# A change to a kernel

A Trainium2 kernel in raw Bass. Each change is traced through the code before it is run; then its result is given, and at the end why.

## The inputs

From the reference program:

~~~python
D_MODEL = 1024
BATCH = 1
SEQ = 256
DEPTH = 1
D_MIX = D_MODEL
D_S5 = D_MIX // 2
S5_GROUP = 16
N_S5_GROUPS = D_S5 // S5_GROUP
S5_STATE = 64
D_GDN = D_MIX - D_S5
GDN_HEAD_DIM = 128
N_GDN_HEADS = D_GDN // GDN_HEAD_DIM
CONV_WIDTH = 4
CHUNK = 64
D_IN = D_S5 + 4 * D_GDN + 2 * N_GDN_HEADS
N_EXPERT_GROUPS = 4
EXPERTS_PER_GROUP = 8
N_EXPERTS = N_EXPERT_GROUPS * EXPERTS_PER_GROUP
TOP_K_IN_GROUP = 2
D_EXPERT = D_MODEL // 4
N_MOD = 6
EPS = 1e-6
DEPTH_2 = 4
N_MIXERS = 3
N_A = (DEPTH_2 + 2) // 3
N_B = (DEPTH_2 + 1) // 3
N_C = DEPTH_2 // 3
D_FF = 2816
NEG_INF = -1e30
HEADS_A = 16
HEAD_DIM_A = D_MODEL // HEADS_A
LEFT_CHUNKS = 8
BAND = (LEFT_CHUNKS + 1) * CHUNK
REL_CLIP = 128
GMLP_CHUNK = 128
D_GATE = D_MODEL
GMLP_GROUPS = 8
GMLP_GROUP_DIM = D_GATE // GMLP_GROUPS
HEADS_C = 8
HEAD_DIM_C = D_MODEL // (2 * HEADS_C)
Q_BLOCK = 128
_drawn_inputs = setup_inputs
def setup_inputs(seed=0):
    out = dict(first_inputs(seed))
    for name, value in second_inputs(seed + 1).items():
        if name != "x":
            out[name + "_2"] = value
    return out
def setup_inputs(seed=0):
    import zlib
    import numpy as np
    out = dict(_drawn_inputs(seed))
    spreads = {}
    factors = {'norm1_g': 3.311,
     'lam_re': 64.0,
     's5_b_re': 4.045,
     's5_b_im': 2.887,
     's5_c_re': 3.217,
     's5_c_im': 3.653,
     'b_glu': 41.285,
     'gdn_norm_g': 3.7,
     'b_ln_g_2': 3.595,
     'b_ln_b_2': 3.162,
     'c_lambda_2': 2.888,
     'norm2_g': 5.974}
    for name, (base, spread) in spreads.items():
        noise = np.random.default_rng([zlib.crc32(name.encode()), seed]).standard_normal(out[name].shape)
        drawn = base * np.exp(spread * noise) if base else spread * noise
        out[name] = jnp.asarray(drawn.astype(out[name].dtype))
    for name, factor in factors.items():
        out[name] = (out[name] * factor).astype(out[name].dtype)
    return out
~~~

## The kernel

This version passes the check below. Parts that the changes do not touch are left out, as marked.

~~~python
import math
from contextlib import ExitStack
import numpy as np
import concourse.bass as bass
from concourse import mybir
F32 = mybir.dt.float32
F32R = mybir.dt.float32r
I32 = mybir.dt.int32
ALU = mybir.AluOpType
ACT = mybir.ActivationFunctionType
AX = mybir.AxisListType.X
P = 128
D = 1024
T = 256
KD = D // P
# ... lines 16 to 18 left out
N_GROUPS = 4
PER_GROUP = 8
D_FF = 2816
HID = 256
FF_STEPS = D_FF // HID
# ... lines 24 to 35 left out
COLS = {}
def _cols(spec):
    at = 0
# ... lines 39 to 75 left out
        self.at = [0, 0, 0]
    def add(self, name, *counts):
        self.base[name] = tuple(self.at)
        self.at = [a + n for a, n in zip(self.at, counts)]
# ... lines 80 to 90 left out
PASSES = []
# ... lines 92 to 96 left out
N_PASS = len(PASSES)
N_BLOCKS = 5
SLABS = []
# ... lines 100 to 104 left out
SLAB_OF = {(e, part): i for i, (e, part, _, _) in enumerate(SLABS)}
N_SLABS = len(SLABS)
FF_PASSES = [(0, 0), (1, 0), (0, 1), (1, 1)] + [(i, t) for i in range(2, FF_STEPS - 2) for t in range(2)] \
    + [(i, t) for t in range(2) for i in (FF_STEPS - 2, FF_STEPS - 1)]
FF_N = len(FF_PASSES)
LAST0, LAST1 = FF_N - 3, FF_N - 1
# ... lines 111 to 116 stand in the diff
FF_SPLIT[2], FF_SPLIT[3] = [6], [7]
for _i in range(2, FF_STEPS - 2):
    FF_SPLIT[2 * _i] = [3 * _i + 2, 3 * _i + 3]
    FF_SPLIT[2 * _i + 1] = [3 * _i + 4]
FF_SPLIT[LAST0 - 2].append(3 * FF_STEPS - 3)
FF_SPLIT[LAST0 - 1] = [3 * FF_STEPS - 2, 3 * FF_STEPS - 4]
FF_SPLIT[LAST0] = [3 * FF_STEPS - 1]
# ... lines 124 to 126 left out
for _l in range(LAYERS):
    _body = [j for n in range(FF_N) for j in FF_SPLIT[n]]
# ... lines 129 to 165 left out
def build(nc, a, out):
    ctx = ExitStack()
    sems = {}
    def S(name):
        if name not in sems:
            sems[name] = ctx.enter_context(nc.semaphore(name))
        return sems[name]
    def sb(name, shape, dt=F32):
        return ctx.enter_context(nc.sbuf_tensor(name, shape, dt))
    with ctx:
        raw, raw_r = [], []
        for s in range(3):
            raw_at = (nc.sbuf_base + 31) // 32 * 32
            raw.append(sb(f"raw{s}", [P, 2048]))
            raw_r.append(nc.alloc_sbuf_tensor_at(f"raw{s}_r", [P, 2048], F32R, offset=raw_at))
        raw0_r, raw1_r, raw2_r = raw_r
        whi = [sb(f"whi{s}", [P, 2048], F32R) for s in range(3)]
        wlo = [sb(f"wlo{s}", [P, 2048], F32R) for s in range(2)]
        wlo2_at = (nc.sbuf_base + 31) // 32 * 32
        wlo.append(sb("wlo2", [P, 2048], F32R))
# ... lines 186 to 194 stand in the diff
        gain_row = sb("gain_row", [P, D])[:]
        scratch = sb("scratch", [P, 4096])
        junk = scratch[:, 0:1024]
        rows = scratch[:, 1024:3072].rearrange("p (s n) -> p s n", s=2)
        sil = scratch[:, 3072:3584]
        h_raw = scratch[:, 3584:4096]
        mats = sb("mats", [P, len(MATS), P])
        cols = sb("cols", [P, NCOLS])
        modc = sb("modc", [P, 4, KD])
        first = sb("first", [P, PER_GROUP + N_GROUPS + N_GROUPS * N_GROUPS])
        small = sb("small", [P, 640])
        half = sb("half", [P, 8])
# ... lines 207 to 221 left out
        psum = ctx.enter_context(nc.psum_tensor("psum", [P, 8, 512], F32))
        acc = psum[:, 0:4, :]
# ... lines 224 to 226 left out
        def col(name, k=0, n=1):
            at = COLS[name][0] + k
# ... lines 229 to 231 left out
        ident = mat("ident")
# ... lines 233 to 244 left out
        def split_hi(act, s, n):
# ... lines 246 to 248 left out
            act.activation(whi[s][:], raw[s][:], ACT.Copy).then_inc(hi_ready[s], 1)
        def split_lo(dve, s, n):
            dve.wait_ge(hi_ready[s], n + 1)
            dve.tensor_tensor(wlo[s][:], raw[s][:], whi[s][:].bitcast(F32), ALU.subtract).then_inc(lo_ready[s], 1)
        places = [(whi[s][:], raw_r[s][:], raw[s][:]) for s in range(3)] + [
            (wlo[0][:], wlo[2][:], wlo2_f[:]),
            (wlo[1][:], place4_lo[:], arena[:, 12288:14336]), (place5_hi[:], place5_lo[:], arena[:, 10240:12288]),
            (place6_hi[:], place6_lo[:], arena[:, 6144:8192]), (place7_hi[:], place7_lo[:], arena[:, 2048:4096])]
        moe_places = places[:4] + [(wlo[1][:], raw3_r[:], raw3),
                                   (act_hi[:].rearrange("p k t -> p (k t)"), act_lo[:].rearrange("p k t -> p (k t)"), act_lo_f[:])]
        slab_loaded = [S(f"slab_loaded{r}") for r in range(8)]
        def place_of(s):
            return (moe_places if STREAM[s][0] == "moe" else places)[PLACE[s]]
        def slab_free(eng, s):
            name, j = STREAM[s]
            if name == "moe":
                e, part = SLABS[j][:2]
                last = max(n for n, p in enumerate(PASSES) if p[0] == e) + 1
            elif name in FFS:
                part = j % 3
                last = pass_no(FFS.index(name), FF_PASSES.index((j // 3, 1))) + 1
# ... lines 270 to 273 left out
            eng.wait_ge(S(("half_used", "pass_gu", "pass_down")[part]), last)
        split_count = [0, 0]
        def slab_hi(act, name, j):
            s = AT[name, j]
            assert s == split_count[0]
            split_count[0] += 1
            hi, _, loaded = place_of(s)
            act.wait_ge(slab_loaded[PLACE[s]], 32 * (USE[s] + 1))
            act.activation(hi, loaded, ACT.Copy).then_inc(S("slab_hi"), 1)
        def slab_lo(dve, name, j):
            s = AT[name, j]
            assert s == split_count[1]
            split_count[1] += 1
            hi, lo, loaded = place_of(s)
            dve.wait_ge(S("slab_hi"), s + 1)
            dve.tensor_tensor(lo, loaded, hi.bitcast(F32), ALU.subtract).then_inc(S("slab_lo"), 1)
        def head_of(name):
            return FF_HEAD if name in FFS else (0, 1, 2, 3)
        def slab_ready(pe, name, j):
            pe.wait_ge(S("slab_lo"), AT[name, j] + 1)
        def slab_views(s, k):
            return (whi[s][:].rearrange("p (k n) -> p k n", k=k), wlo[s][:].rearrange("p (k n) -> p k n", k=k))
        def three(pe, out_ap, lhs, rhs, first, last):
            pe.matmul(out_ap, lhs[0], rhs[0], start=first, stop=False)
            pe.matmul(out_ap, lhs[0], rhs[1], start=False, stop=False)
            return pe.matmul(out_ap, lhs[1], rhs[0], start=False, stop=last)
        def proj_t(pe, views, bank, act0=None, act_k=KD, m0=0):
            hi, lo = views
            for m in range(2):
                for k in range(act_k):
                    if act0 is not None and m == 0 and k % 2 == 0:
                        pe.wait_ge(S("act_lo"), act0 + 2 + k // 2 + 1)
# ... lines 306 to 317 left out
        def proj_n(pe, views, out_of, first_done=None, act0=None, part_of=quarter_of, tiles=(0, 1)):
            hi, lo = views
            for t in tiles:
                for k in range(KD):
                    if act0 is not None and part_of(t, k):
                        pe.wait_ge(S("act_lo"), act0 + part_of(t, k))
# ... lines 324 to 403 left out
        def turn_hi_act(act, n, t):
            for h in range(2):
                act.wait_ge(S("transposed"), 2 * N_PIECES + 4 * (n - 2) + 2 * t + h + 1)
                act.activation(turn_part(act_hi, t, h), th_view(psum[:, 2 * t + h, :]), ACT.Copy).then_inc(S("act_hi"), 1)
        def turn_lo_dve(dve, n, t):
            for h in range(2):
                dve.wait_ge(S("act_hi"), act_before(turn_act_index(n)) + 2 * t + h + 1)
                dve.tensor_tensor(turn_part(act_lo, t, h), th_view(psum[:, 2 * t + h, :]), turn_part(act_hi, t, h).bitcast(F32), ALU.subtract)\
                   .then_inc(S("act_lo"), 1)
# ... lines 413 to 432 left out
        def pre_dve(dve):
            for q, piece in enumerate(PIECES):
                dve.wait_ge(S("act_hi"), q + 1)
                dve.tensor_tensor(act_piece(act_lo, piece), act_piece(act_f, piece), act_piece(act_hi, piece).bitcast(F32), ALU.subtract)\
                   .then_inc(S("act_lo"), 1)
        def pre_mod_act(act, n, n_act, n_f, scales, shifts):
# ... lines 439 to 448 left out
            for q, piece in enumerate(PIECES):
# ... lines 450 to 453 left out
                act.activation(act_piece(act_hi, piece), act_piece(act_f, piece), ACT.Copy).then_inc(S("act_hi"), 1)
# ... lines 455 to 462 left out
        def split_dve(dve, n_act):
            for q in range(4):
                dve.wait_ge(S("act_hi"), act_before(n_act) + q + 1)
                dve.tensor_tensor(act_lo[:, 2 * q:2 * q + 2, :], act_f[:, 2 * q:2 * q + 2, :],
                                  act_hi[:, 2 * q:2 * q + 2, :].bitcast(F32), ALU.subtract).then_inc(S("act_lo"), 1)
        def split_act(act, n_act, n_f):
            for q in range(4):
                act.wait_ge(S("act_f"), 8 * n_f + 2 * q + 2)
                act.activation(act_hi[:, 2 * q:2 * q + 2, :], act_f[:, 2 * q:2 * q + 2, :], ACT.Copy)\
                   .then_inc(S("act_hi"), 1)
# ... lines 473 to 489 left out
        def y_wait(eng, n, t, h):
            l, part = divmod(n, 3)
            if part == 1 and t:
                eng.wait_ge(S("mix_used"), mix_uses(l, n_mix(l) + 2 * h + 1))
            elif part == 1:
                eng.wait_ge(S("y_ready"), 2 + 2 * n + h + 1)
            elif h:
                eng.wait_ge(S("pass_down"), pass_no(2 * l + part // 2, LAST1 if t else LAST0) + 1)
            else:
                eng.wait_ge(S("y_ready"), 2 + 2 * n + t + 1)
# ... lines 500 to 517 left out
        def post_gain(dve, n, t, h):
# ... lines 519 to 524 left out
            dve.tensor_tensor(xn(t)[:, hs], acc[:, 2 * t + h, :], rows[:, row % 2, hs], ALU.mult).then_inc(S("y_gained"), 1)
        def post_x(dve, n, t):
            dve.wait_ge(S("y_gained"), 2 * NT * n + 2 * t + 2)
            dve.wait_ge(S("post_rstd"), NT * n + t + 1)
            for h in range(2):
                hs = slice(h * HALF, (h + 1) * HALF)
# ... lines 531 to 534 left out
                post_pool(pool, n, 1.0 if n % 3 == 1 else 0.5, (t,))
                if n < 3 * LAYERS - 1:
                    pre_pool(pool, n + 3, (t,))
        lg = arena[:, 0:72].rearrange("p (t n) -> p t n", t=NT)
        sel4 = arena[:, 256:320].rearrange("p (t e g) -> p t e g", t=NT, e=PER_GROUP)
# ... lines 540 to 582 stand in the diff
        def ff_next(f):
            return f"mix{f // 2}" if f % 2 == 0 else FFS[f + 1] if f + 1 < len(FFS) else None
        def ff_pe(pe, f):
            for n in range(FF_N):
                ff_up(pe, f, n, 0)
                if n == 0 and f and f % 2 == 0:
                    ff_down(pe, f - 1, LAST1)
                elif n == LAST0 + 1:
                    ff_down(pe, f, LAST0)
                elif n not in (0, 2):
                    ff_turn(pe, f, n - 1)
                ff_up(pe, f, n, 1)
                if n == LAST1 and ff_next(f):
                    turn_pe(pe, ff_norm(f) + 1, 0)
                if n not in (0, 2, LAST0 + 1):
                    ff_down(pe, f, n - 1)
                if n in (1, LAST0, LAST1):
                    ff_turn(pe, f, n)
# ... lines 601 to 616 stand in the diff
            for j in FF_HEAD[2 + f % 2:]:
                slab_hi(act, name, j)
# ... lines 619 to 663 stand in the diff
            n_in, n_out = ff_norm(f), ff_norm(f) + 1
            if f % 2 == 0:
                for j in FF_HEAD[2:]:
                    slab_lo(dve, name, j)
                if f:
                    post_gain(dve, n_in - 3, 1, 0)
                    post_gain(dve, n_in - 3, 1, 1)
                    post_x(dve, n_in - 3, 1)
# ... lines 672 to 710 stand in the diff
            for j in which or range(2):
                if name:
                    split_hi(act, *slab_at(name, j))
        def head_dve(dve, name, *which):
# ... lines 715 to 729 left out
        def cols_pe(pe, name, n0, n1, evac0, act0):
            def one(i, s, act0=None):
                pe.wait_ge(lo_ready[s], i + (PLAN.base[name][s] + 1))
                pe.wait_ge(S("proj_evac"), i * 2 + (evac0 + s - 1))
                proj_t(pe, slab_views(s, KD), 4 + s, act0=act0).then_inc(slab_used[s], 1)
# ... lines 735 to 765 left out
        def wo_pe(pe, l):
            for t in range(NT):
                for j in range(4):
# ... lines 769 to 774 left out
                    elif j % 2:
                        last.then_inc(S("y_ready"), 1)
# ... lines 777 to 813 left out
        at = [64]
# ... lines 815 to 836 left out
        def ada_load(sp, j):
# ... lines 838 to 844 left out
            sp.dma_start(ada_tiles[b].rearrange("p (k n) -> p k n", k=KD), col_slab(a["w_ada"], 256 * j)).then_inc(S(f"ada_loaded{b}"), 16)
# ... lines 846 to 858 left out
        def ada_dve(dve, done, j):
            dve.wait_ge(S("ada_used"), j + 1)
            sem = S("proj_evac" if j < ADA_FIRST else "ada_evac")
            part, c = divmod(j, D // 256)
# ... lines 863 to 866 left out
            else:
                if part < 2:
                    dve.tensor_tensor(diag[:], ada_bank(j).rearrange("p (k n) -> p k n", k=2), rep(ident, 2), ALU.mult).then_inc(sem, 1)
                else:
                    r = slice(32 * c, 32 * c + 32)
                    picked = diag[r].rearrange("p t n -> p (t n)").rearrange("p (k i) -> p k i", k=KD)
                    dve.tensor_tensor(picked, ada_bank(j)[r].rearrange("p (i k) -> p k i", k=KD),
                                      ident[r, r].unsqueeze(1).to_broadcast([32, KD, 32]), ALU.mult).then_inc(sem, 1)
# ... lines 875 to 893 left out
        def s5_param_act(act):
            act.wait_ge(S("cols_loaded"), 16)
            act.activation(c_act, col("c", 0, KD), ACT.Silu).then_inc(S("s5_act"), 1)
            act.activation(step_s, col("log_step", 0, 16), ACT.Exp).then_inc(S("s5_act"), 1)
            act.wait_ge(S("s5_dve"), S5_DVE["s5_lr"][0])
            act.activation(rad_s, lr_s, ACT.Exp).then_inc(S("s5_act"), 1)
# ... lines 900 to 902 left out
        def s5_param_dve(dve, done):
# ... lines 904 to 921 left out
            for lv in range(1, 8):
# ... lines 923 to 926 left out
                dve.tensor_tensor(b_re, pw_a, pw_b, ALU.subtract).then_inc(S("s5_dve"), 1)
# ... lines 928 to 945 left out
        def table_part(eng, done, lv, im, at0, sem):
# ... lines 947 to 952 left out
            eng.tensor_tensor((e_im if im else e_re)[:, :, dst], m1, m2, ALU.add if im else ALU.subtract).then_inc(sem, 1)
# ... lines 954 to 972 left out
        def s5_c_dve(dve, done):
# ... lines 974 to 979 left out
            dve.scalar_tensor_tensor(cx_nim, cx_nim, -1.0, m1, ALU.mult, ALU.subtract).then_inc(S("s5_dve"), 1)
        def s5_carry_pool(pool, done):
            for gg in range(CS5):
                js = slice(gg, S5_TILES, 4)
# ... lines 984 to 989 left out
                pool.tensor_tensor(carry_im[:, js], carry_im[:, js], pw_b[:, js], ALU.add).then_inc(S("s5_pool"), 1)
# ... lines 991 to 1089 left out
        def s5_dve(dve, done):
            dve.wait_ge(S("s5_pool"), S5_POOL["table"][6])
            for g, (c, gg) in enumerate(S5_GROUPS):
# ... lines 1093 to 1097 left out
                js = slice(gg, S5_TILES, 4)
# ... lines 1099 to 1189 left out
        def gdn_pe(pe):
# ... lines 1191 to 1210 left out
            for bank, rhs in ((2, kb), (4, qn)):
                for e in range(TH):
                    ts = slice((e % 2) * P, (e % 2 + 1) * P)
# ... lines 1214 to 1284 left out
        def gdn_act(act):
            for i in range(3):
                act.wait_ge(S("convolved"), 2 * i + 2)
                act.activation(qkv[i], qkv[i], ACT.Silu).then_inc(S("qkv"), 1)
# ... lines 1289 to 1292 left out
            act.activation(e_s, e_s, ACT.Exp, scale=-1.0).then_inc(S("gdn_act"), 1)
            act.activation(bg_s, bg_s, ACT.Exp, scale=-1.0).then_inc(S("gdn_act"), 1)
            act.activation(ea_s, col("a_log", 0, TH), ACT.Exp).then_inc(S("gdn_act"), 1)
# ... lines 1296 to 1300 left out
            act.activation(eg, banks(4), ACT.Exp).then_inc(S("gdn_act"), 1)
            act.wait_ge(S("gc"), 1)
            act.activation(egc_s, gc_s, ACT.Exp).then_inc(S("gdn_act"), 1)
            act.wait_ge(S("tail"), 1)
            act.activation(tail_s, tail_s, ACT.Exp).then_inc(S("gdn_act"), 1)
            act.wait_ge(S("diff"), 1)
            act.activation(diff, diff, ACT.Exp).then_inc(S("gdn_act"), 1)
            head_act(act, "w_out")
            act.wait_ge(S("gdn_pe"), GDN_PE["kc"][0])
            act.activation(nkc, psum[:, 0, :], ACT.Copy, scale=-1.0).then_inc(S("gdn_act"), 1)
            act.wait_ge(S("gdn_pe"), GDN_PE["v_new"][0])
            act.activation(vn0, psum[:, 1, :], ACT.Copy).then_inc(S("gdn_act"), 1)
            act.wait_ge(S("gdn_pe"), GDN_PE["state"][0])
            act.activation(s1, psum[:, 6, :], ACT.Copy).then_inc(S("gdn_act"), 1)
            act.wait_ge(S("gdn_pe"), GDN_PE["v_new"][1])
            act.activation(vn1, psum[:, 7, :], ACT.Copy).then_inc(S("gdn_act"), 1)
            act.wait_ge(S("gdn_pe"), GDN_PE["gdn_o"][0])
            act.activation(o_sq, banks(2), ACT.Square).then_inc(S("gdn_act"), 1)
            act.activation(o_f, banks(2), ACT.Copy).then_inc(S("gdn_act"), 1)
            act.wait_ge(S("head_sums"), 2)
            act.activation(o_r, psum[:, 4, 0:TH], ACT.Sqrt, bias=eps_col, scale=1.0 / DK).then_inc(S("head_root"), 1)
        def gdn_dve(dve, done):
# ... lines 1323 to 1357 left out
            dve.tensor_tensor(tail_s, last_g, gc_s.rearrange("p (h t) -> p h t", h=HEADS)[:, :, 0], ALU.subtract).then_inc(S("tail"), 1)
# ... lines 1359 to 1380 left out
            for lv in range(LEVELS):
# ... lines 1382 to 1385 left out
                for hf in range(2):
                    if lv:
# ... lines 1388 to 1390 left out
                        dve.tensor_tensor(mt, mt, half_blocks(psum[:, 4 + hf, :], lv, 1), ALU.subtract).then_inc(S("inv_done"), 1)
# ... lines 1392 to 1412 left out
        gexp = tiny(NT * N_GROUPS)
        geq = tiny(NT * N_GROUPS)
        gmax, gden, wmax, m1, m2, pair_e, w1, w2 = (tiny(NT) for _ in range(8))
# ... lines 1416 to 1423 left out
        flat = [ap[:].rearrange("p k t -> p (k t)") for ap in (act_f, act_hi, act_lo)]
        def block_r(b, lo):
            base = block4_r[:] if b == 4 else blocks_r[:, 2048 * b:2048 * (b + 1)]
            return base[:, 1024 * lo:1024 * (lo + 1)]
        def block_part(b, lo, half):
            return block_r(b, lo)[:, half * 512:(half + 1) * 512]
        def mod_part(q, half):
            return flat[0][:, (q % 2) * 1024 + half * 512:(q % 2) * 1024 + (half + 1) * 512]
        def mask(t, b):
            return diag[:, t, :] if b == 4 else junk[:, t * 512 + b * P:t * 512 + (b + 1) * P]
# ... lines 1434 to 1440 stand in the diff
            return psum[:, 6 * t:6 * t + 2, :]
        moe_h, moe_sil = (lambda n: pair_of(h_raw, n)), (lambda n: pair_of(sil, n))
        def first_places(eng, r):
            for w in ((0,), (1,), (2,), (0, 2), (1,), (0, 1))[r]:
                eng.wait_ge(slab_used[w], PLAN.base["end"][w])
        def router_pe(pe):
            for t in range(NT):
                for k in range(KD):
                    for q, (pt, k0, nk, _) in enumerate(PIECES):
                        if (pt, k0) == (t, k):
                            pe.wait_ge(S("act_f"), 8 * 2 + sum(p[2] for p in PIECES[:q + 1]) // 2)
# ... lines 1452 to 1482 left out
        def gate_up_pe(pe, n, half):
            e, _, _, b, first_of, last_of = PASSES[n]
            s = SLAB_OF[e, half]
            hi, lo = (ap.rearrange("p (g k n) -> p k g n", g=2, k=4) for ap in place_of(s)[:2])
            if n == first_pass(b):
                pe.wait_ge(S("moe_block_lo"), 2 * Q_OF[b] + half + 1)
            if half == 0 and n >= 2:
                pe.wait_ge(S("pass_turned_lo"), n - 1)
            if first_of:
                pe.wait_ge(S("slab_lo"), s + 1)
# ... lines 1493 to 1497 left out
            last.then_inc(S("pass_gu" if half else "half_used"), 1)
        def turn_h_pe(pe, n):
            pe.wait_ge(S("pass_h"), n + 1)
            for j in range(2):
                last = pe.transpose(gate_up(n)[:, j * P:(j + 1) * P], moe_h(n)[:, j * P:(j + 1) * P], ident)
            last.then_inc(S("pass_turned"), 1)
        def down_pe(pe, n):
            e, _, _, b, first_of, _ = PASSES[n]
            s = SLAB_OF[e, 2]
            pe.wait_ge(S("pass_turned_lo"), n + 1)
            if first_of:
                pe.wait_ge(S("slab_lo"), s + 1)
# ... lines 1510 to 1514 left out
            hi, lo = (ap.rearrange("p (j n) -> p j n", j=2) for ap in place_of(s)[:2])
            hh, hl = (pair_of(ap, n) for ap in turned_h)
            for m in range(2):
                for j in range(2):
                    js, ms = slice(j * P, (j + 1) * P), slice(m * 512, (m + 1) * 512)
                    last = three(pe, moe_acc(b)[:, m, :], (hh[:, js], hl[:, js]), (hi[:, j, ms], lo[:, j, ms]),
                                 n == first_pass(b) and j == 0, n == last_pass(b) and j == 1)
            last.then_inc(S("pass_down"), 1)
# ... lines 1523 to 1528 left out
        def moe_pe(pe):
# ... lines 1530 to 1549 left out
            pe.wait_ge(S("pass_turned_lo"), N_PASS - 1)
# ... lines 1551 to 1560 left out
        def block_hi_act(act, q):
            b = BLOCK_ORDER[q]
            for half in range(2):
                act.wait_ge(S("moe_block_f"), 2 * q + half + 1)
                act.activation(block_part(b, 0, half), mod_part(q, half), ACT.Copy).then_inc(S("moe_block_hi"), 1)
        def y_hi_act(act, b):
            act.wait_ge(S("pass_down"), last_pass(b) + 1)
# ... lines 1568 to 1576 stand in the diff
            slab_hi(act, "moe", 1)
            for n, (e, _, _, b, first_of, _) in enumerate(PASSES):
                fresh = n + 1 < N_PASS and PASSES[n + 1][4]
                for done_b in range(3):
                    if last_pass(done_b) + 2 == n:
                        y_hi_act(act, done_b)
                if fresh:
                    slab_hi(act, "moe", SLAB_OF[PASSES[n + 1][0], 0])
                if n:
                    turned_hi_act(act, n - 1)
                if fresh:
                    slab_hi(act, "moe", SLAB_OF[PASSES[n + 1][0], 1])
                if n < 4:
                    block_hi_act(act, n + 1)
                if n == 4:
                    act.wait_ge(S("moe_turned_raw"), 1)
                    act.activation(turned_r[:, 0:4 * T], banks(2, 2), ACT.Copy)
                    act.activation(turned_r[:, 4 * T:], psum[:, 4, 0:T], ACT.Copy).then_inc(S("moe_turned_masks"), 1)
# ... lines 1595 to 1615 left out
        def moe_h_dve(dve, n):
            _, _, j, b, _, _ = PASSES[n]
            dve.wait_ge(S("pass_sil"), n + 1)
            if n >= 2:
                dve.wait_ge(S("pass_turned"), n - 1)
            w = slot_w[:, b * PER_GROUP + j:b * PER_GROUP + j + 1]
            dve.scalar_tensor_tensor(moe_h(n), moe_sil(n), w, gate_up(n)[:, 256:512], ALU.mult, ALU.mult).then_inc(S("pass_h"), 1)
        def y_lo_dve(dve, b):
            dve.wait_ge(S("moe_y_hi"), b + 1)
            dve.tensor_tensor(block_r(b, 1).rearrange("p (m n) -> p m n", m=2), moe_acc(b),
                              block_r(b, 0).rearrange("p (m n) -> p m n", m=2).bitcast(F32), ALU.subtract).then_inc(S("moe_y_lo"), 1)
        def router_dve(dve, done):
# ... lines 1628 to 1638 left out
            best(gexp, N_GROUPS, gmax, geq, first[:, 4:8]).then_inc(S("moe_groups"), 1)
            dve.tensor_tensor(by(gexp, 4), by(gexp, 4), bc(gmax, 4), ALU.subtract).then_inc(S("group_diff"), 1)
# ... lines 1641 to 1659 left out
            turns = bass.AP(tensor=ranks[:].tensor, offset=ranks[:].offset + 1, ap=[ranks[:].ap[0], [2 * N_GROUPS, NT], [1, N_GROUPS], [1, N_GROUPS]])
            done(dve.tensor_tensor(keys_g.rearrange("p (t d g) -> p t d g", t=NT, d=N_GROUPS), turns,
                                   star.unsqueeze(1).unsqueeze(1).to_broadcast([P, NT, N_GROUPS, N_GROUPS]), ALU.mult))
            done(dve.reduce_sum(keys, keys_g.rearrange("p (e g) -> p e g", g=N_GROUPS), AX))
# ... lines 1664 to 1667 left out
                    last = dve.tensor_scalar(mask(t, b), slot_no[:, at0:at0 + P], keys[:, 4 * t + d:4 * t + d + 1], None, ALU.is_equal)
                last.then_inc(S("moe_mask"), 1)
            done(best(sel, PER_GROUP, m1, oh1, first[:, 0:8]))
            done(dve.scalar_tensor_tensor(sel, oh1, -3.0e38, sel, ALU.mult, ALU.add))
# ... lines 1672 to 1682 stand in the diff
            done(dve.tensor_tensor(w2, w1, pair_e, ALU.mult))
            done(dve.tensor_tensor(by(oh1, 8), by(oh1, 8), bc(w1, 8), ALU.mult))
            done(dve.tensor_tensor(by(oh2, 8), by(oh2, 8), bc(w2, 8), ALU.mult))
            dve.tensor_tensor(oh1, oh1, oh2, ALU.add).then_inc(S("moe_weights"), 1)
            block_lo_dve(dve, 0)
            slab_lo(dve, "moe", 0)
            slab_lo(dve, "moe", 1)
# ... lines 1690 to 1715 left out
        def residual_dve(dve, done):
            gate = mod[:, 2 * D:3 * D].rearrange("p (b n) -> p b n", b=2)
            for t in range(NT):
                if t:
                    dve.wait_ge(slab_used[1], PLAN.base["w_out"][1] + 2)
                else:
                    dve.wait_ge(S("y_ready"), 2)
                done(dve.tensor_tensor(xn(t).rearrange("p (b n) -> p b n", b=2), acc[:, 2 * t:2 * t + 2, :], gate, ALU.mult))
                dve.tensor_tensor(x[:, t, :], x[:, t, :], xn(t), ALU.add).then_inc(S("x_ready"), 1)
        def moe_residual_dve(dve, done):
            gate = mod[:, 5 * D:6 * D].rearrange("p (b n) -> p b n", b=2)
# ... lines 1727 to 1788 left out
        def qkv_act(act, l, j0, j1):
            name = f"mix{l}"
            for j in range(j0, j1):
                if KINDS[l] == 2 and j == 6:
                    act.wait_ge(S("lam_sum"), 1)
                    act.activation(lam_e, psum[:, 7, 0:2], ACT.Exp).then_inc(S("lam_exp"), 1)
                act.wait_ge(S("mix_used"), mix_uses(l, j))
                bank = psum[:, 4 + (j if j < 4 else j % 2), :].rearrange("p (m t) -> p m t", m=2)
                if j < 4:
                    act.activation(v_a[:, :, j * 256:(j + 1) * 256], bank, ACT.Copy).then_inc(S("proj_evac"), 1)
                elif j < 8:
                    act.activation(q_a[:, 2 * j - 8:2 * j - 6, :], bank, ACT.Copy, scale=0.125).then_inc(S("proj_evac"), 1)
                else:
                    act.activation(k_a[:, 2 * j - 16:2 * j - 14, :], bank, ACT.Copy).then_inc(S("proj_evac"), 1)
# ... lines 1803 to 1907 left out
        def att_act(act, l):
# ... lines 1909 to 1919 left out
            def read_out(g):
                act.wait_ge(S("att_o"), TURNS * n + g + 1)
                o = psum[:, 6 + g % 2, 0:T]
                if KINDS[l] == 0:
                    act.activation(act_f[:, g, :], o, ACT.Copy).then_inc(S("act_f"), 1)
# ... lines 1925 to 1931 left out
            for g in range(TURNS):
# ... lines 1933 to 1936 left out
                act.activation(pt_a, banks(4, 2)[:, 0:2 * SC], ACT.Copy).then_inc(S("pt"), 1)
# ... lines 1938 to 2076 left out
        def _(sp):
# ... lines 2078 to 2092 left out
            def ff_halves(f, j):
                i, part = divmod(j, 3)
# ... lines 2095 to 2105 left out
            def expert_halves(j):
                _, part, pos, in_group = SLABS[j]
# ... lines 2108 to 2165 left out
        def _(act):
# ... lines 2167 to 2169 left out
            for part in (2, 5):
                gate = slice(part * D, (part + 1) * D)
# ... lines 2172 to 2319 left out
    for name, part in parts.items():
# ... lines 2321 to 2345 left out
~~~

## The check

Each version is built for the chip and then run in the instruction-level simulator with its race detector on. The run must end, and the outputs must be finite and agree with the reference within bounds. A version can fail by a data race, a semaphore race, a deadlock, NaN or inf, wrong values, a read of memory that it has not written, or a refusal by the build. The simulator fills memory that was never written with NaN and refuses most reads of bytes that still belong to an earlier tile.

## Change 1, to the kernel above

~~~diff
--- before.py
+++ after.py
@@ -111,6 +111,13 @@
 FFS = [f"ff{l}{h}" for l in range(LAYERS) for h in "ab"]
 def pass_no(f, n):
     return N_PASS + FF_N * f + n
+def by_hidden(n):
+    return 2 <= FF_PASSES[n][0] < FF_STEPS - 2
+N_TILED = sum(not by_hidden(n) for n in range(FF_N))
+def turned_before(f, n):
+    return N_PASS + N_TILED * f + sum(not by_hidden(q) for q in range(n))
+def sums_before(f, n):
+    return (FF_N - N_TILED) * f + sum(by_hidden(q) for q in range(n))
 FF_HEAD = (0, 1, 3, 4)
 FF_SPLIT = {n: [] for n in range(FF_N)}
 FF_SPLIT[1] = [2, 5]
@@ -186,9 +193,11 @@
         wlo2_f = nc.alloc_sbuf_tensor_at("wlo2_f", [P, 2048], F32, offset=wlo2_at)
         x = sb("x", [P, NT, D])
         act_f = sb("act_f", [P, KD, T])
-        act_hi = sb("act_hi", [P, KD, T], F32R)
-        act_lo_at = (nc.sbuf_base + 31) // 32 * 32
-        act_lo = sb("act_lo", [P, KD, T], F32R)
+        act_at = (nc.sbuf_base + 31) // 32 * 32
+        act_both = sb("act_both", [P, 2, KD, T], F32R)
+        act_hi = nc.alloc_sbuf_tensor_at("act_hi", [P, KD, T], F32R, offset=act_at)
+        act_lo_at = act_at + 4 * KD * T
+        act_lo = nc.alloc_sbuf_tensor_at("act_lo", [P, KD, T], F32R, offset=act_lo_at)
         act_lo_f = nc.alloc_sbuf_tensor_at("act_lo_f", [P, KD * T], F32, offset=act_lo_at)
         h_hi = sb("h_hi", [P, 2, T], F32R)
         h_lo = sb("h_lo", [P, 2, T], F32R)
@@ -540,43 +549,63 @@
         turned_h = [ap[:].rearrange("p m t -> p (m t)") for ap in (h_hi, h_lo)]
         def pair_of(ap, n):
             return ap[:, (n % 2) * 256:(n % 2 + 1) * 256]
+        def ff_banks_free(pe, f, n):
+            g = pass_no(f, n)
+            if by_hidden(n) and by_hidden(n - 2):
+                pe.wait_ge(S("pass_h"), g - 1)
+            elif by_hidden(n):
+                pe.wait_ge(S("pass_turned_lo"), pass_no(f, 1 if n % 2 == 0 else 3) + 1)
+            elif n >= 4:
+                pe.wait_ge(S("pass_h"), pass_no(f, FF_N - 6 + (n - FF_N + 4) // 2) + 1)
+            else:
+                pe.wait_ge(S("pass_turned_lo"), g - 3)
         def ff_up(pe, f, n, half):
             i, t = FF_PASSES[n]
-            g = pass_no(f, n)
             if i == 0:
                 pe.wait_ge(S("act_lo"), act_before(turn_act_index(ff_norm(f))) + 2 * t + half + 1)
             if half == 0:
-                pe.wait_ge(S("pass_turned_lo"), g - 3)
+                ff_banks_free(pe, f, n)
             if t == 0:
                 slab_ready(pe, FFS[f], 3 * i + half)
             hi, lo = (ap.rearrange("p (g k n) -> p k g n", g=2, k=4) for ap in place_of(AT[FFS[f], 3 * i + half])[:2])
             for c in range(4):
                 k = 4 * half + c
-                ts = slice(t * P, (t + 1) * P)
-                last = three(pe, gate_up(g).rearrange("p (g n) -> p g n", g=2), (act_hi[:, k, ts], act_lo[:, k, ts]),
-                             (hi[:, c, :, :], lo[:, c, :, :]), k == 0, k == KD - 1)
+                if by_hidden(n):
+                    cs = slice(t * P, (t + 1) * P)
+                    for g in range(2):
+                        both = hidden_banks(n)[:, g, :, :]
+                        pe.matmul(both, hi[:, c, g, cs], act_both[:, :, k, :], start=k == 0, stop=False)
+                        last = pe.matmul(both[:, 0, :], lo[:, c, g, cs], act_hi[:, k, :], start=False, stop=k == KD - 1)
+                else:
+                    ts = slice(t * P, (t + 1) * P)
+                    last = three(pe, tiled_bank(n).rearrange("p (g n) -> p g n", g=2), (act_hi[:, k, ts], act_lo[:, k, ts]),
+                                 (hi[:, c, :, :], lo[:, c, :, :]), k == 0, k == KD - 1)
             last.then_inc(S("pass_gu" if half else "half_used"), 1)
         def ff_turn(pe, f, n):
+            if by_hidden(n):
+                return
             g = pass_no(f, n)
             pe.wait_ge(S("pass_h"), g + 1)
             for j in range(2):
-                last = pe.transpose(gate_up(g)[:, j * P:(j + 1) * P], pair_of(h_raw, g)[:, j * P:(j + 1) * P], ident)
+                last = pe.transpose(tiled_bank(n)[:, j * P:(j + 1) * P], pair_of(h_raw, g)[:, j * P:(j + 1) * P], ident)
             last.then_inc(S("pass_turned"), 1)
         def ff_down(pe, f, n):
-            i, t = FF_PASSES[n]
+            i, part = FF_PASSES[n]
             g = pass_no(f, n)
             pe.wait_ge(S("pass_turned_lo"), g + 1)
-            if t == 0:
+            if part == 0:
                 slab_ready(pe, FFS[f], 3 * i + 2)
             hi, lo = (ap.rearrange("p (j n) -> p j n", j=2) for ap in place_of(AT[FFS[f], 3 * i + 2])[:2])
             hh, hl = (pair_of(ap, g) for ap in turned_h)
-            for m in range(2):
-                for j in range(2):
-                    js, ms = slice(j * P, (j + 1) * P), slice(m * 512, (m + 1) * 512)
-                    last = three(pe, acc[:, 2 * t + m, :], (hh[:, js], hl[:, js]), (hi[:, j, ms], lo[:, j, ms]),
-                                 i == 0 and j == 0, i == FF_STEPS - 1 and j == 1)
-                if m == 0 and i == FF_STEPS - 1:
-                    last.then_inc(S("y_ready"), 1)
+            for t in range(2) if by_hidden(n) else (part,):
+                for m in range(2):
+                    for j in (part,) if by_hidden(n) else range(2):
+                        at, ms = t if by_hidden(n) else j, slice(m * 512, (m + 1) * 512)
+                        js = slice(at * P, (at + 1) * P)
+                        last = three(pe, acc[:, 2 * t + m, :], (hh[:, js], hl[:, js]), (hi[:, j, ms], lo[:, j, ms]),
+                                     i == 0 and j == 0, i == FF_STEPS - 1 and j == 1)
+                    if m == 0 and i == FF_STEPS - 1:
+                        last.then_inc(S("y_ready"), 1)
             last.then_inc(S("pass_down"), 1)
         def ff_norm(f):
             return 2 + 3 * (f // 2) + 2 * (f % 2)
@@ -601,16 +630,34 @@
                 if n == 1:
                     turn_pe(pe, ff_norm(f), 1)
                     ff_down(pe, f, 1)
-        def silu_act(act, g):
-            act.wait_ge(S("pass_gu"), g + 1)
-            if g >= 2:
-                act.wait_ge(S("pass_h"), g - 1)
-            act.activation(pair_of(sil, g), gate_up(g)[:, 0:256], ACT.Silu).then_inc(S("pass_sil"), 1)
-        def turned_hi_act(act, g):
-            act.wait_ge(S("pass_turned"), g + 1)
-            if g >= 2:
-                act.wait_ge(S("pass_down"), g - 1)
-            act.activation(pair_of(turned_h[0], g), gate_up(g)[:, 0:256], ACT.Copy).then_inc(S("pass_turned_hi"), 1)
+        def silu_act(act, n):
+            act.wait_ge(S("pass_gu"), n + 1)
+            if n >= 2:
+                act.wait_ge(S("pass_h"), n - 1)
+            act.activation(pair_of(sil, n), gate_up(n)[:, 0:256], ACT.Silu).then_inc(S("pass_sil"), 1)
+        def turned_hi_act(act, n):
+            act.wait_ge(S("pass_turned"), n + 1)
+            if n >= 2:
+                act.wait_ge(S("pass_down"), n - 1)
+            act.activation(pair_of(turned_h[0], n), gate_up(n)[:, 0:256], ACT.Copy).then_inc(S("pass_turned_hi"), 1)
+        def ff_silu_act(act, f, n):
+            g = pass_no(f, n)
+            if by_hidden(n):
+                act.wait_ge(S("pass_sum"), sums_before(f, n) + 1)
+            else:
+                act.wait_ge(S("pass_gu"), g + 1)
+            act.wait_ge(S("pass_h"), g - 1)
+            gate = hidden_banks(n)[:, 0, 0, :] if by_hidden(n) else tiled_bank(n)[:, 0:256]
+            act.activation(pair_of(sil, g), gate, ACT.Silu).then_inc(S("pass_sil"), 1)
+        def ff_hi_act(act, f, n):
+            g = pass_no(f, n)
+            if by_hidden(n):
+                act.wait_ge(S("pass_h"), g + 1)
+            else:
+                act.wait_ge(S("pass_turned"), turned_before(f, n) + 1)
+            act.wait_ge(S("pass_down"), g - 1)
+            h = pair_of(h_raw, g) if by_hidden(n) else tiled_bank(n)[:, 0:256]
+            act.activation(pair_of(turned_h[0], g), h, ACT.Copy).then_inc(S("pass_turned_hi"), 1)
         def ff_act(act, f):
             name, nxt = FFS[f], ff_next(f)
             n_in, n_out = ff_norm(f), ff_norm(f) + 1
@@ -619,45 +666,63 @@
             if f and f % 2 == 0:
                 post_act(act, n_in - 3, 1)
             slab_hi(act, name, FF_SPLIT[1][0])
-            silu_act(act, pass_no(f, 0))
+            ff_silu_act(act, f, 0)
             if f:
                 turn_sums_act(act, n_in, 1)
             slab_hi(act, name, FF_SPLIT[1][1])
-            turned_hi_act(act, pass_no(f, 0))
-            silu_act(act, pass_no(f, 1))
-            turned_hi_act(act, pass_no(f, 1))
+            ff_hi_act(act, f, 0)
+            ff_silu_act(act, f, 1)
+            ff_hi_act(act, f, 1)
             turn_hi_act(act, n_in, 1)
             for n in range(2, LAST0):
-                if n > 2:
-                    turned_hi_act(act, pass_no(f, n - 1))
-                for j in FF_SPLIT[n]:
-                    slab_hi(act, name, j)
-                silu_act(act, pass_no(f, n))
-            turned_hi_act(act, pass_no(f, LAST0 - 1))
-            silu_act(act, pass_no(f, LAST0))
+                if n in (3, 4):
+                    ff_hi_act(act, f, n - 1)
+                if by_hidden(n):
+                    ff_silu_act(act, f, n)
+                    slab_hi(act, name, FF_SPLIT[n][0])
+                    ff_hi_act(act, f, n)
+                    for j in FF_SPLIT[n][1:]:
+                        slab_hi(act, name, j)
+                else:
+                    for j in FF_SPLIT[n]:
+                        slab_hi(act, name, j)
+                    ff_silu_act(act, f, n)
+            ff_hi_act(act, f, LAST0 - 1)
+            ff_silu_act(act, f, LAST0)
             slab_hi(act, name, FF_SPLIT[LAST0][0])
             if nxt:
                 slab_hi(act, nxt, head_of(nxt)[0])
-            turned_hi_act(act, pass_no(f, LAST0))
+            ff_hi_act(act, f, LAST0)
             post_act(act, n_out - 3, 0)
             if nxt:
                 slab_hi(act, nxt, head_of(nxt)[1])
-            silu_act(act, pass_no(f, LAST0 + 1))
+            ff_silu_act(act, f, LAST0 + 1)
             if nxt:
                 turn_sums_act(act, n_out, 0)
-            turned_hi_act(act, pass_no(f, LAST0 + 1))
-            silu_act(act, pass_no(f, LAST1))
+            ff_hi_act(act, f, LAST0 + 1)
+            ff_silu_act(act, f, LAST1)
             if nxt:
                 turn_hi_act(act, n_out, 0)
-            turned_hi_act(act, pass_no(f, LAST1))
-        def h_dve(dve, g):
+            ff_hi_act(act, f, LAST1)
+        def turned_lo_dve(dve, n):
+            dve.wait_ge(S("pass_turned_hi"), n + 1)
+            dve.tensor_tensor(pair_of(turned_h[1], n), gate_up(n)[:, 0:256], pair_of(turned_h[0], n).bitcast(F32), ALU.subtract)\
+               .then_inc(S("pass_turned_lo"), 1)
+        def ff_sum_dve(dve, f, n):
+            dve.wait_ge(S("pass_gu"), pass_no(f, n) + 1)
+            dve.reduce_sum(hidden_banks(n)[:, :, 0, :], hidden_banks(n).rearrange("p g s t -> p g t s"), AX).then_inc(S("pass_sum"), 1)
+        def ff_h_dve(dve, f, n):
+            g = pass_no(f, n)
             dve.wait_ge(S("pass_sil"), g + 1)
-            if g >= 2:
-                dve.wait_ge(S("pass_turned"), g - 1)
-            dve.tensor_tensor(pair_of(h_raw, g), pair_of(sil, g), gate_up(g)[:, 256:512], ALU.mult).then_inc(S("pass_h"), 1)
-        def turned_lo_dve(dve, g):
+            if n < 2 or not by_hidden(n - 2):
+                dve.wait_ge(S("pass_turned"), turned_before(f, n - 2) + 1 if n >= 2 else turned_before(f, 0) - 2 + n + 1)
+            up = hidden_banks(n)[:, 1, 0, :] if by_hidden(n) else tiled_bank(n)[:, 256:512]
+            dve.tensor_tensor(pair_of(h_raw, g), pair_of(sil, g), up, ALU.mult).then_inc(S("pass_h"), 1)
+        def ff_lo_dve(dve, f, n):
+            g = pass_no(f, n)
             dve.wait_ge(S("pass_turned_hi"), g + 1)
-            dve.tensor_tensor(pair_of(turned_h[1], g), gate_up(g)[:, 0:256], pair_of(turned_h[0], g).bitcast(F32), ALU.subtract)\
+            h = pair_of(h_raw, g) if by_hidden(n) else tiled_bank(n)[:, 0:256]
+            dve.tensor_tensor(pair_of(turned_h[1], g), h, pair_of(turned_h[0], g).bitcast(F32), ALU.subtract)\
                .then_inc(S("pass_turned_lo"), 1)
         def ff_dve(dve, f):
             name, nxt = FFS[f], ff_next(f)
@@ -672,39 +737,47 @@
             else:
                 post_x(dve, n_in - 3, 1)
                 slab_lo(dve, name, FF_HEAD[3])
-            h_dve(dve, pass_no(f, 0))
+            ff_h_dve(dve, f, 0)
             slab_lo(dve, name, FF_SPLIT[1][0])
             if f:
                 pre_rows_dve(dve, n_in, (1,))
-            turned_lo_dve(dve, pass_no(f, 0))
+            ff_lo_dve(dve, f, 0)
             slab_lo(dve, name, FF_SPLIT[1][1])
-            h_dve(dve, pass_no(f, 1))
-            turned_lo_dve(dve, pass_no(f, 1))
+            ff_h_dve(dve, f, 1)
+            ff_lo_dve(dve, f, 1)
             turn_lo_dve(dve, n_in, 1)
             for n in range(2, LAST0):
-                if n > 2:
-                    turned_lo_dve(dve, pass_no(f, n - 1))
-                for j in FF_SPLIT[n]:
-                    slab_lo(dve, name, j)
-                h_dve(dve, pass_no(f, n))
-            turned_lo_dve(dve, pass_no(f, LAST0 - 1))
-            h_dve(dve, pass_no(f, LAST0))
+                if n in (3, 4):
+                    ff_lo_dve(dve, f, n - 1)
+                if by_hidden(n):
+                    ff_sum_dve(dve, f, n)
+                    ff_h_dve(dve, f, n)
+                    slab_lo(dve, name, FF_SPLIT[n][0])
+                    ff_lo_dve(dve, f, n)
+                    for j in FF_SPLIT[n][1:]:
+                        slab_lo(dve, name, j)
+                else:
+                    for j in FF_SPLIT[n]:
+                        slab_lo(dve, name, j)
+                    ff_h_dve(dve, f, n)
+            ff_lo_dve(dve, f, LAST0 - 1)
+            ff_h_dve(dve, f, LAST0)
             slab_lo(dve, name, FF_SPLIT[LAST0][0])
-            turned_lo_dve(dve, pass_no(f, LAST0))
+            ff_lo_dve(dve, f, LAST0)
             if nxt:
                 slab_lo(dve, nxt, head_of(nxt)[0])
             post_gain(dve, n_out - 3, 0, 0)
             post_gain(dve, n_out - 3, 0, 1)
             post_x(dve, n_out - 3, 0)
-            h_dve(dve, pass_no(f, LAST0 + 1))
+            ff_h_dve(dve, f, LAST0 + 1)
             if nxt:
                 slab_lo(dve, nxt, head_of(nxt)[1])
                 pre_rows_dve(dve, n_out, (0,))
-            turned_lo_dve(dve, pass_no(f, LAST0 + 1))
-            h_dve(dve, pass_no(f, LAST1))
+            ff_lo_dve(dve, f, LAST0 + 1)
+            ff_h_dve(dve, f, LAST1)
             if nxt:
                 turn_lo_dve(dve, n_out, 0)
-            turned_lo_dve(dve, pass_no(f, LAST1))
+            ff_lo_dve(dve, f, LAST1)
         def slab_at(name, j):
             return PLAN.slab_at(name, j)
         def head_act(act, name, *which):
@@ -1434,7 +1507,11 @@
         def gathered(q, half):
             return psum[:, 2 + 2 * (q % 2) + half, :]
         def gate_up(n):
-            return psum[:, 6 + n % 2, :] if n < N_PASS else psum[:, 4 + n % 4, :]
+            return psum[:, 6 + n % 2, :]
+        def tiled_bank(n):
+            return psum[:, 4 + (n if n < 4 else n - (FF_N - 4)), :]
+        def hidden_banks(n):
+            return psum[:, 4 + 2 * (n % 2):6 + 2 * (n % 2), :].rearrange("p g (s t) -> p g s t", s=2)
         def moe_acc(b):
             return psum[:, 0:2, :] if b < 3 else psum[:, 2 * b - 4:2 * b - 2, :]
         def moe_y(t):
@@ -1568,9 +1645,9 @@
             act.activation(block_r(b, 0).rearrange("p (m n) -> p m n", m=2), moe_acc(b), ACT.Copy).then_inc(S("moe_y_hi"), 1)
         def moe_act(act):
             act.wait_ge(S("group_diff"), 1)
-            act.activation(gexp, gexp, ACT.Exp).then_inc(S("group_exp"), 1)
+            act.activation(gexp, gexp, ACT.Exp).then_inc(S("moe_exp"), 1)
             act.wait_ge(S("pair_diff"), 1)
-            act.activation(pair_e, pair_e, ACT.Exp).then_inc(S("pair_exp"), 1)
+            act.activation(pair_e, pair_e, ACT.Exp).then_inc(S("moe_exp"), 1)
             act.activation(warm, warm, ACT.Silu)
             block_hi_act(act, 0)
             slab_hi(act, "moe", 0)
@@ -1672,11 +1749,11 @@
             done(best(sel, PER_GROUP, m2, oh2, first[:, 0:8]))
             dve.tensor_tensor(pair_e, m2, m1, ALU.subtract).then_inc(S("pair_diff"), 1)
             block_dve(dve, 0, 0)
-            dve.wait_ge(S("group_exp"), 1)
+            dve.wait_ge(S("moe_exp"), 1)
             done(dve.reduce_sum(gden, by(gexp, 4), AX))
             done(dve.reciprocal(gden, gden))
             block_dve(dve, 0, 1)
-            dve.wait_ge(S("pair_exp"), 1)
+            dve.wait_ge(S("moe_exp"), 2)
             done(dve.tensor_scalar(w1, pair_e, 1.0, None, ALU.add))
             done(dve.reciprocal(w1, w1))
             done(dve.tensor_tensor(w1, w1, gden, ALU.mult))
~~~

### Trace

1. Hunks in order.
- H1: helpers `by_hidden`, `N_TILED`, `turned_before`, `sums_before`.
- H2: `act_hi`, `act_lo` become aliases at offsets inside a new `act_both` [P,2,KD,T].
- H3: `ff_banks_free`; hidden-major matmuls in `ff_up` into `hidden_banks`; `ff_turn` skipped for hidden passes; `ff_down` loops over both t.
- H4: ACT functions `ff_silu_act`, `ff_hi_act`; new semaphore `pass_sum`.
- H5: ACT reorder; DVE `ff_sum_dve`, `ff_h_dve`, `ff_lo_dve`.
- H6: DVE reorder.
- H7: `gate_up` is MoE only; `tiled_bank`, `hidden_banks`.
- H8, H9: `group_exp` and `pair_exp` merge into `moe_exp`.

2. Numbers. FF_STEPS = 11, FF_N = 4+14+4 = 22, LAST0 = 19, LAST1 = 21. Passes 4..17 have i = 2..8 and are hidden. Passes 18..21 are (9,0), (10,0), (9,1), (10,1). N_TILED = 8. `tiled_bank`: n = 0..3 and n = 18..21 both map to banks 4..7. Hidden: even n uses banks 4,5, odd n uses 6,7.

3. `act_both`. Size 2·8·256·4 = 16384 B, the old total; `act_lo_at` = `act_at` + 8192. No instruction writes under the name `act_both`: the bytes are written as `act_hi` and `act_lo` by `turn_hi_act` and `turn_lo_dve`, all four pieces waited for by `ff_up` at n = 0 and n = 2 through `act_lo`, before the first read at n = 4. So the bytes are written and ordered. Whether the simulator refuses a read under another name is not shown by the printed lines, and the Trainium skill does not say. The printed `raw_r` and `act_lo_f` aliases read loaded bytes under a second name too, which suggests address tracking but does not prove it for a declared-and-never-written tensor. This stays open.

4. Hidden matmuls. `both` is [P,2,256] fp32 = 512 columns, one bank. The moving operand `act_both[:, :, k, :]` has 2×256 elements, step 2048 elements, inside a row of 4096. With `start=k == 0` the hi matmul clears and rewrites all 512 columns of bank g; the lo matmul accumulates on columns 0:256. g = 0 and g = 1 are different banks, so one start does not clear the other group. Result: s=0 holds hi·hi + lo·hi, s=1 holds hi·lo; their sum equals `three`.

5. `ff_sum_dve`. One PSUM input viewed p g t s, fp32 output in PSUM over slot s=0, two banks. Output (g,t) overwrites only input (g,t,0), which was read to form it; later elements read other addresses. The Trainium skill, "VectorE: DVE Perf Modes", gives `tensor_reduce` only the 1× mode, so no split-port overlap arises. It waits `pass_gu` ≥ g+1. Could ACT touch these banks at that time? Its previous read of them is silu(n−2), which precedes h(n−2), which PE waited for before up(n).

6. Sum → silu → h. `pass_sum` count for f=0, n=4 is 1; n=17 is 14; f=1, n=4 is 15, matching `sums_before`+1. `ff_h_dve` waits `pass_sil` ≥ g+1, which follows the sum's completion through ACT, so the DVE read of bank g=1 is ordered behind its own write.

7. Bank release in `ff_banks_free`.
- n=4 (banks 4,5, earlier passes 0,1): `pass_turned_lo` ≥ pass 1 done. n=5 (banks 6,7): pass 3 done.
- Banks 0..3 under `turn_pe` are untouched.
- n=6..17: `pass_h` ≥ g−1 is h(n−2), the last reader.
- n=18: 16+0 = 16; n=19: 16; n=20: 17; n=21: 17. Banks 4,5 belong to pass 16, banks 6,7 to pass 17. Correct.
- n=0..3: `pass_turned_lo` ≥ g−3 is lo of the previous block's pass 18+n, bank 4+n. Previously the bank was 4+g%4; it is now fixed by n. Part of the use of banks 4..7 by mixer code around the block edges is left out. If N_PASS+22f is not a multiple of 4 the assignment differs from before: 22f mod 4 alternates 0, 2, so the old code had both placements and the new code has one. The deciding lines are not printed.

8. `h_raw` reuse. h(n) overwrites the pair of n−2. For tiled n−2 the wait is `turned_before(f, n-2)+1`: n=4 gives base+3, the turn of pass 2; n=20 gives base+4+1, the turn of pass 18. For n=0,1: base−1 and base, the previous passes 20 and 21. For hidden n−2 the readers are ACT hi(n−2) and DVE lo(n−2). DVE issued lo(n−2) after waiting `pass_turned_hi`, which orders hi(n−2). The lo read against the h write is same-engine. Is there a semaphore path? h(n) follows up(n) on PE; PE ran down(n−2) before up(n), waiting `pass_turned_lo` ≥ g−1. That wait closes it.

9. `turned_h` reuse: hi(n) waits `pass_down` ≥ g−1; lo(n) follows hi(n). `sil` reuse waits `pass_h` ≥ g−1. lo(n) reads `h_raw` after hi(n), which waited `pass_h` ≥ g+1.

10. Coverage of hi and lo. ACT: hi 0, 1; hi 2 at n=3; hi 3 at n=4; hi 4..17 in loop; n=18 gives silu only; hi 18 after the loop; then 19, 20, 21. Each appears once, in order. DVE lo matches. `pass_turned` increments 8 per block, as N_TILED.

11. Deadlock. PE at n: up(n,0), turn(n−1), up(n,1), down(n−1).
- n=4: ACT hi(3) needs turn(3), which follows up(4,0), needing slab 6 (split at n=2) and lo(1). DVE: lo(3), then sum(4) needs up(4,1), slab 7 (n=3). No cycle.
- Hidden n: ACT silu(n), slab[0], hi(n), slab[1]. For i: FF_SPLIT[2i] = [3i+2, 3i+3], [2i+1] = [3i+4]. down(2i) needs 3i+2, split before lo(2i). up(2i+2,0) needs 3i+3, split in step 2i; up(2i+2,1) needs 3i+4, split in step 2i+1 after h, which needs only up(2i+1).
- hi(n) waits down(n−2), issued at PE step n−1.
- FF_SPLIT[17] = [28, 30], [18] = [31, 29], [19] = [32]. up(18,1) needs 28; up(19,0) needs 30 and h(16); turn(18) needs h(18), after slabs 31, 29; down(18) needs 29.
- Slab order on both engines equals FF_SPLIT order, so the asserts hold. Load waits use `slab_free` at pass (i,1), whose PE position is unchanged; place assignment is left out.

12. Values in `ff_down`. Hidden h is [hidden chunk `part`, 256 tokens]; lhs takes token columns t, rhs `hi[:, part, ms]`. Passes (i,0) and (i,1) together cover both chunks and both t. Starts occur at (0,0) and (0,1), passes 0 and 2, before pass 4; stops at i=10. The `cs` slice picks the same chunk for gate and up. The ACT write of `turned_h[0]` stays F32R.

13. `moe_exp`. Both increments come from ACT, whose queue the Trainium skill, "PSUM — Partial Sum Buffer", states is strict FIFO; the second is issued behind `pair_diff`. Value 1 belongs to the first Exp, value 2 needs both.

14. Weighing. No printed line yields a certain fault. Open items are the `act_both` alias read, the builder's acceptance of the PSUM-to-PSUM strided reduce, and unprinted bank use at block edges. The riskiest printed access is the in-place sum on reused banks, closed by `pe.wait_ge(S("pass_h"), g - 1)` and the `pass_gu` wait. The forecast is a pass.

Verdict before the run: it passes the check (chance of passing: 62 in 100).

### Result

The version read memory that it had not written, or went out of bounds.

~~~text
RuntimeError: Attempt to read data for sbuf tensor act_both (id: 21) accessed memory that's potentially conflicting with
  - act_hi_53 (line 198, 
~~~

## Trying a fix

The message, cut after "line 198,", names `act_both` (id 21) as the tensor read and `act_hi_53`, declared at line 198, as the conflicting one. Step 3 of the trace left this open. `turn_hi_act` writes the bytes as `act_hi` and `turn_lo_dve` as `act_lo`; `ff_up` at n = 4 reads them as `act_both[:, :, k, :]`, a name that nothing writes. The change set this off by making the two tensors separate overlapping allocations. The printed aliases such as `raw0_r` differ: `slab_lo` writes the lo place before the matmul reads that same name. The repair must give writers and readers one tensor. Making both names slices of `act_both` does so for every user, left-out ones included; `act_lo_f` stays, since it is loaded and read under its own name.

~~~diff
--- before.py
+++ after.py
@@ -196,7 +196,7 @@
         act_at = (nc.sbuf_base + 31) // 32 * 32
         act_both = sb("act_both", [P, 2, KD, T], F32R)
-        act_hi = nc.alloc_sbuf_tensor_at("act_hi", [P, KD, T], F32R, offset=act_at)
+        act_hi = act_both[:, 0, :, :]
         act_lo_at = act_at + 4 * KD * T
-        act_lo = nc.alloc_sbuf_tensor_at("act_lo", [P, KD, T], F32R, offset=act_lo_at)
+        act_lo = act_both[:, 1, :, :]
         act_lo_f = nc.alloc_sbuf_tensor_at("act_lo_f", [P, KD * T], F32, offset=act_lo_at)
         h_hi = sb("h_hi", [P, 2, T], F32R)
~~~

Every write of the two halves now carries the name `act_both`, so the combined read finds its own bytes. Addresses and the space total stay the same. New risks are a left-out use that needs a tensor handle instead of a slice, and the overlap of `act_lo_f` with one half; `arena` with its places is likely the same pattern. Bank use at the block edges could hide a second fault. A pass is somewhat more likely than not. Chance of passing: 66 in 100.

The patched version stopped with an error in the simulator.

~~~text
RuntimeError: an output partially overlaps an input of the same instruction, and the engine reads and writes as it goes rather than reading the whole input first, so it would read bytes it has already written. Use disjoint tensors, an exact alias, or a layout whose writes trail its reads.
~~~

### A second try, on top of the first

The first fault is gone: the run no longer complains of `act_both`, and another fault that it hid now shows. The message, which names no tensor, says that an output partially overlaps an input of its instruction. `ff_sum_dve` fits: it reads 2·256·2 values of `hidden_banks(n)` and writes the 512 sums over slot s = 0, half of those bytes. Step 5 wrongly accepted this. The sums need a disjoint home. Free words exist: `sil` starts at column 3072 of `scratch` and `h_raw` at 3584, so one output of stride 512 puts the gate sum in pass g's `sil` half and the up sum in its `h_raw` half. Silu and the product then overwrite exact aliases. PE's `ff_down` of pass n − 2, issued before `ff_up` of n, waited for that pass's lo, closing the earlier reads.

~~~diff
--- before.py
+++ after.py
@@ -648,5 +648,5 @@
                 act.wait_ge(S("pass_gu"), g + 1)
             act.wait_ge(S("pass_h"), g - 1)
-            gate = hidden_banks(n)[:, 0, 0, :] if by_hidden(n) else tiled_bank(n)[:, 0:256]
+            gate = pair_of(sil, g) if by_hidden(n) else tiled_bank(n)[:, 0:256]
             act.activation(pair_of(sil, g), gate, ACT.Silu).then_inc(S("pass_sil"), 1)
         def ff_hi_act(act, f, n):
@@ -711,5 +711,7 @@
         def ff_sum_dve(dve, f, n):
             dve.wait_ge(S("pass_gu"), pass_no(f, n) + 1)
-            dve.reduce_sum(hidden_banks(n)[:, :, 0, :], hidden_banks(n).rearrange("p g s t -> p g t s"), AX).then_inc(S("pass_sum"), 1)
+            at = (pass_no(f, n) % 2) * 256
+            sums = scratch[:, 3072:4096].rearrange("p (g n) -> p g n", g=2)[:, :, at:at + 256]
+            dve.reduce_sum(sums, hidden_banks(n).rearrange("p g s t -> p g t s"), AX).then_inc(S("pass_sum"), 1)
         def ff_h_dve(dve, f, n):
             g = pass_no(f, n)
@@ -717,5 +719,5 @@
             if n < 2 or not by_hidden(n - 2):
                 dve.wait_ge(S("pass_turned"), turned_before(f, n - 2) + 1 if n >= 2 else turned_before(f, 0) - 2 + n + 1)
-            up = hidden_banks(n)[:, 1, 0, :] if by_hidden(n) else tiled_bank(n)[:, 256:512]
+            up = pair_of(h_raw, g) if by_hidden(n) else tiled_bank(n)[:, 256:512]
             dve.tensor_tensor(pair_of(h_raw, g), pair_of(sil, g), up, ALU.mult).then_inc(S("pass_h"), 1)
         def ff_lo_dve(dve, f, n):
~~~

The reduce now reads PSUM and writes SBUF, with no shared byte, and the two in-place steps are exact aliases. `pass_sum` still rises once per hidden pass and no space is added. The new risk is the earlier write to the `sil` and `h_raw` halves: it rests on `pass_gu` and the PE order, for passes 4 and 5 through the downs of 2 and 3. Left-out bank use at block edges, which the simulator has not reached, weighs most. Chance of passing: 68 in 100.

The patched version passed the check.

The run confirms that one tensor for both halves and disjoint sums satisfy the check; a chip was not run. The patch cures both refusals and keeps the hidden-major passes. It gives up summing in PSUM. Four statements need care. "Every write of the two halves now carries the name `act_both`" is too wide: `act_lo_f` still lies over the lo half under its own name, and the lines that load the slab places are left out. "Step 5 wrongly accepted this" holds for the verdict, not for step 5's element order, which is right. "which the simulator has not reached" is too wide: the edge entering f = 0 precedes the first sum. "loaded and read under its own name" guesses at a left-out load.

## Why change 1 failed

The rule on names comes from the check and the first message: the simulator refuses most reads of bytes that still belong to another tensor. Before the change, `act_hi` and `act_lo` were separate tensors, each written and read under its own name. By the code only the checker objects: the reads hit the same addresses before and after the repair, and the `act_lo` waits in `ff_up` at n = 0 and n = 2 order them behind all four pieces.

The second rule comes from the second message: an output may be disjoint from an input or alias it exactly, and a partial overlap is refused unless its writes trail its reads. In the view `p g t s`, sum (g, t) is written after its two inputs and no later sum reads that word, yet the simulator refused it. The printed lines thus do not show that a chip would go wrong. Before the change no pass summed in PSUM; `h_dve` read a PSUM bank and wrote `h_raw` in SBUF, which share no byte. A chip was not run.

The trace in hindsight. Step 3 found the fact, "No instruction writes under the name `act_both`", and left it open. It said a refusal "is not shown by the printed lines", yet the check states that the simulator refuses most reads of bytes that still belong to an earlier tile.

Its comfort had no support: "The printed `raw_r` and `act_lo_f` aliases read loaded bytes under a second name too". This was assumed without following `places`. Each entry is (hi, lo, loaded): `slab_lo` reads `loaded` and writes `lo`, so in the printed lines `raw_r` is written under its own name before a matmul reads it. The load that fills `act_lo_f` is left out, so these aliases give no precedent.

Step 5 proved from element order that the in-place sum gives the right values. It did not ask whether the check accepts a partial overlap, and the second run refused it. Step 14 was right to call that sum risky, but "closed by" two semaphore waits misses the point: a wait orders instructions and says nothing of the overlap inside one. The build did accept the reduce; the simulator did not.

The counts in steps 2, 6, 7 and 11 recount correctly. Three statements are too broad. In step 5, "Its previous read of them is silu(n−2)" holds only for n = 6..17: at n = 4 and 5 the last printed ACT reads of those banks are the hi copies of passes 1 and 3, which the `pass_turned_lo` waits of step 7 cover. In step 7, "lo of the previous block's pass 18+n, bank 4+n" does not hold at f = 0, where pass g−4 is a MoE pass in bank 6 or 7. In step 8, "the previous passes 20 and 21" likewise does not hold at f = 0, where the two turns waited for are those of the last two MoE passes. The patched version keeps those waits and passed.

To carry over. When a change lays several SBUF tensors over the same bytes with `alloc_sbuf_tensor_at`, list for each read the tensor through which those bytes were last written. If it differs from the tensor being read, expect the simulator to refuse most such reads even where semaphores order them. Then compare each instruction's output with its own inputs: a partial overlap can be refused even where the element order looks safe.
